# A change to a kernel

A Trainium2 kernel in raw Bass. Each change is traced through the code before it is run; then its result is given, and at the end why.

## The inputs

From the reference program:

~~~python
D_MODEL = 1024
BATCH = 1
SEQ = 1024
DEPTH = 2
DEC_BATCH = 8
DEC_SEQ = 1
PAST_LEN = 1024
PAGE_SIZE = 128
N_EVEN = (DEPTH + 1) // 2
N_ODD = DEPTH // 2
EPS = 1e-6
DN_HEADS = 4
DN_DK = 128
DN_DV = 128
DN_CONV = 4
DN_CHUNK = 64
SW_HEADS = 8
SW_KV_HEADS = 2
SW_GROUP = SW_HEADS // SW_KV_HEADS
SW_HD = 64
WINDOW = 128
GLA_HEADS = 4
GLA_DK = 128
GLA_DV = 256
GLA_RANK = 16
GLA_TAU = 16.0
GLA_CHUNK = 64
D_FF = 4 * D_MODEL
DN_QK = DN_HEADS * DN_DK
DN_V = DN_HEADS * DN_DV
DN_CONV_CH = 2 * DN_QK + DN_V
SW_Q = SW_HEADS * SW_HD
SW_KV = SW_KV_HEADS * SW_HD
EVEN_IN = DN_CONV_CH + DN_V + 2 * DN_HEADS + SW_Q + 2 * SW_KV
EVEN_MIX = DN_V + SW_Q
GLA_QK = GLA_HEADS * GLA_DK
GLA_V = GLA_HEADS * GLA_DV
ODD_IN = 2 * GLA_QK + 2 * GLA_V + GLA_RANK
kernel_name = "hybrid_deltanet_swa_gla_step"
_drawn_inputs = setup_inputs
def setup_inputs(seed: int = 0) -> dict:
    key = jax.random.key(seed)
    ks = iter(jax.random.split(key, 32))
    nrm = lambda shape, s: jax.random.normal(next(ks), shape, jnp.float32) * s
    return {
        "x_prompt": nrm((BATCH, SEQ, D_MODEL), 1.0),
        "x_sample": nrm((DEC_BATCH, DEC_SEQ, D_MODEL), 1.0),
        "state_dn": nrm((N_EVEN, DEC_BATCH, DN_HEADS, DN_DK, DN_DV), 0.1),
        "state_dn_conv": nrm((N_EVEN, DEC_BATCH, DN_CONV - 1, DN_CONV_CH), 1.0),
        "cache_swa_k": nrm((N_EVEN, DEC_BATCH, WINDOW, SW_KV_HEADS, SW_HD), 1.0),
        "cache_swa_v": nrm((N_EVEN, DEC_BATCH, WINDOW, SW_KV_HEADS, SW_HD), 1.0),
        "state_gla": nrm((N_ODD, DEC_BATCH, GLA_HEADS, GLA_DK, GLA_DV), 0.3),
        "norm_mix": 1.0 + nrm((DEPTH, D_MODEL), 0.02),
        "norm_mlp": 1.0 + nrm((DEPTH, D_MODEL), 0.02),
        "norm_final": 1.0 + nrm((D_MODEL,), 0.02),
        "even_w_in": nrm((N_EVEN, D_MODEL, EVEN_IN), D_MODEL ** -0.5),
        "dn_conv_w": nrm((N_EVEN, DN_CONV, DN_CONV_CH), DN_CONV ** -0.5),
        "dn_a_log": jnp.log(jax.random.uniform(next(ks), (N_EVEN, DN_HEADS), jnp.float32, 1.0, 16.0)),
        "dn_dt_bias": nrm((N_EVEN, DN_HEADS), 0.1),
        "dn_norm": 1.0 + nrm((N_EVEN, DN_DV), 0.02),
        "sw_sinks": nrm((N_EVEN, SW_HEADS), 0.5),
        "even_w_out": nrm((N_EVEN, EVEN_MIX, D_MODEL), EVEN_MIX ** -0.5),
        "gla_w_in": nrm((N_ODD, D_MODEL, ODD_IN), D_MODEL ** -0.5),
        "gla_w_gate_up": nrm((N_ODD, GLA_RANK, GLA_QK), GLA_RANK ** -0.5),
        "gla_b_gate": nrm((N_ODD, GLA_QK), 0.1),
        "gla_norm": 1.0 + nrm((N_ODD, GLA_DV), 0.02),
        "gla_w_out": nrm((N_ODD, GLA_V, D_MODEL), GLA_V ** -0.5),
        "mlp_w_up": nrm((DEPTH, D_MODEL, D_FF), D_MODEL ** -0.5),
        "mlp_w_down": nrm((DEPTH, D_FF, D_MODEL), D_FF ** -0.5),
    }
def setup_inputs(seed=0):
    import zlib
    import numpy as np
    out = dict(_drawn_inputs(seed))
    spreads = {}
    factors = {'norm_final': 8.147,
     'dn_norm': 5.963,
     'sw_sinks': 5.642,
     'gla_norm': 26.822,
     'norm_mlp': 2.699}
    for name, (base, spread) in spreads.items():
        noise = np.random.default_rng([zlib.crc32(name.encode()), seed]).standard_normal(out[name].shape)
        drawn = base * np.exp(spread * noise) if base else spread * noise
        out[name] = __import__('jax').numpy.asarray(drawn.astype(out[name].dtype))
    for name, factor in factors.items():
        out[name] = (out[name] * factor).astype(out[name].dtype)
    return out
~~~

## The kernel

This version passes the check below. Parts that the changes do not touch are left out, as marked.

~~~python
import concourse.bass as bass
from concourse import mybir
from contextlib import ExitStack
from dataclasses import dataclass
F32 = mybir.dt.float32
F32R = mybir.dt.float32r
U32 = mybir.dt.uint32
ALU = mybir.AluOpType
ACT = mybir.ActivationFunctionType
AX = mybir.AxisListType
P = 128
D = 1024
# ... lines 13 to 17 left out
HEADS = 4
# ... lines 19 to 29 left out
GDV = 256
# ... lines 31 to 71 left out
    def at(self, turn, name):
        return turn * len(self.names) + self.place[name]
# ... lines 74 to 107 left out
def make_plan(c):
# ... lines 109 to 124 left out
    def projection(half, layer, norm):
        c.first["proj", layer, half.name] = n["g"]
        if layer == 0:
            for slot, t0 in ((T_Q, 0), (T_K, 4), (T_V, 8)):
                for t in range(4):
                    tile(half, 0, "conv", t0 + t, cols_view(even, (t0 + t) * P), slot=slot + t, norm=norm,
# ... lines 131 to 195 left out
    c.before = {}
# ... lines 197 to 204 left out
def make(nc, es, ins, outs):
# ... lines 206 to 208 left out
    def at(name, shape, offset, dt=F32):
        return nc.alloc_sbuf_tensor_at(name, shape, dt, offset=offset)
# ... lines 211 to 214 left out
    c.at, c.sem = at, sem
    c.counted = {}
    def marks(name, names):
        if name not in c.counted:
            c.counted[name] = Marks(sem(name), names)
        return c.counted[name]
    c.marks = marks
# ... lines 222 to 235 left out
    c.gates = take("gate_consts", [8, 4])
# ... lines 237 to 255 left out
    c.ps = es.enter_context(nc.psum_tensor("ps", [P, 8, 512], F32))
# ... lines 257 to 282 left out
    bank = 2 * ((tile.g if g is None else g) % 2)
# ... lines 284 to 292 left out
    at, owed = -1, 0
# ... lines 294 to 317 left out
def setup_buffers(c):
    at = c.slot_at["b"](0)
    c.rows = c.at("prompt_rows", [P, NB, D], at)
# ... lines 321 to 326 left out
    (c.consts, c.turned, c.placed, c.gated) = map(c.sem, ("consts", "rows_turned", "rows_placed", "gates_made"))
def setup_sync(c, sp):
# ... lines 329 to 350 left out
    sp.dma_start(c.gates[0:4, 1:2], ins["dn_dt_bias"].rearrange("e h -> h e")).then_inc(c.gates_in, 16)
    sp.dma_start(c.gates[0:4, 2:3], ins["dn_a_log"].rearrange("e h -> h e")).then_inc(c.gates_in, 16)
    sp.dma_start(c.sinks[:], ins["sw_sinks"].rearrange("e h -> (e h)").partition_broadcast(P)).then_inc(c.gates_in, 16)
SETUP_CONSTS = 7
def setup_gpsimd(c, pool):
# ... lines 356 to 359 left out
    g.memset(c.gates[:], -1.0).then_inc(c.consts, 1)
    pool.wait_ge(c.consts, 4)
    g.memset(c.gates[0:4, 0:1], 1.0).then_inc(c.consts, 1)
    g.memset(c.gates[:, 1:2], 0.0).then_inc(c.consts, 1)
# ... lines 364 to 390 left out
def setup_tensor(c, pe):
# ... lines 392 to 394 left out
    c.nc.tensor.transpose(c.ps[:, 3, 0:V_ROWS], c.vrows[:], c.ident[0:V_ROWS, 0:V_ROWS]).then_inc(c.turned, 1)
    turn_rows(c, pe, 1)
def turn_rows(c, pe, k):
# ... lines 398 to 401 left out
        last = c.nc.tensor.transpose(c.ps[:, 4 + k % 4, b * P:(b + 1) * P], c.rows[:, b, k * P:(k + 1) * P], c.ident[:])
    last.then_inc(c.turned, 1)
# ... lines 404 to 408 left out
def setup_vector(c, dve):
    place_rows(c, dve, 0)
    dve.wait_ge(c.turned, 2)
    c.nc.vector.tensor_copy(c.vcols[:, 0:V_ROWS], c.ps[:, 3, 0:V_ROWS]).then_inc(c.placed, 1)
    split_lower(c, dve, c.nc.vector, c.tiles[0])
def place_rows(c, dve, k):
    dve.wait_ge(c.turned, k + 2 if k else 1)
# ... lines 416 to 485 left out
        bank, slot = 2 * (g % 2), g % 2
# ... lines 487 to 522 left out
        last = c.nc.tensor.matmul(c.ps[:, 2 * ((g + 1) % 2) + i, 0:half.width], c.ones[:], sums_buffer(c, norm)[:, half.cols(i)],
                                  start=True, stop=True)
# ... lines 525 to 527 left out
    bank = 2 * ((g + 1) % 2)
# ... lines 529 to 779 left out
        self.T = c.marks("late_turned", "x0 x1 x2 x3 x4 x5 x6 x7 s b")
        self.S = c.marks("late_placed", "x0 x1 x2 x3 x4 x5 x6 x7 s b")
        self.paces = [3] * 10
    def tensor(self, pe):
        c, t, S = self.c, self.c.nc.tensor, self.S
# ... lines 785 to 808 left out
        c, a, T = self.c, self.c.nc.scalar.activation, self.T
# ... lines 810 to 828 left out
class Turn:
    def __init__(self, marks, turn):
        self.marks, self.turn = marks, turn
    def __call__(self, name):
        return self.marks.done(self.turn, name)
    def at(self, name):
        return self.marks.sem, self.marks.at(self.turn, name)
class DeltaGates(Phase):
    def __init__(self, c, half, area, need):
        self.c, self.half, self.need = c, half, need
        n = half.n
        self.y, self.t1, self.mask = area("gate_in", [8, n]), area("gate_tmp", [8, n]), area("chunk_mask", [8, n])
        self.sq, self.r = area("unit_squares", [P, HEADS, n]), area("unit_factor", [P, n])
        turn = half.index
        self.T = Turn(c.marks("unit_by_tensor", "sum0 " + " ".join(f"wide{i}" for i in range(HEADS)) + " sum1 "
                              + " ".join(f"wide{i + HEADS}" for i in range(HEADS))), turn)
        self.S = Turn(c.marks("gate_by_scalar", "exp ln l0 e0 l1 e1"), turn)
        self.V = Turn(c.marks("gate_by_vector", "y low soft decay sum " + " ".join(f"u{i}" for i in range(8))), turn)
        self.G = Turn(c.marks("gate_by_gpsimd", "mask0 mask1 " + " ".join(f"s{i}" for i in range(8))), turn)
# ... lines 848 to 856 left out
        rows = self.c.proj[self.half.name][:, T_AB, :]
# ... lines 858 to 882 left out
    def tensor(self, pe):
# ... lines 884 to 888 left out
        for group in range(2):
# ... lines 890 to 902 left out
            for turn in range(half.pieces):
                pe.wait_ge(*self.S.at(f"e{group}"))
                for i in self.round(group, turn):
# ... lines 906 to 912 left out
                    last.then_inc(*self.T(f"wide{i}"))
# ... lines 914 to 920 left out
        c, half, bank = self.c, self.half, self.bank(i)
        return c.ps[:, bank, 0:half.width] if half.pieces == 1 else c.ps[:, bank:bank + 2, 0:half.width]
    def scalar(self, act):
# ... lines 924 to 926 left out
        else:
            act.wait_ge(c.gates_in, 48)
            a(c.gates[0:4, 2:3], c.gates[0:4, 2:3], ACT.Exp).then_inc(c.gated, 1)
        yield
        act.wait_ge(*self.V.at("low"))
        a(self.t1[:], self.t1[:], ACT.Exp).then_inc(*self.S("exp"))
        act.wait_ge(*self.S.at("exp"))
        a(self.t1[:], self.t1[:], ACT.Ln, bias=c.ones[0:8, 0:1]).then_inc(*self.S("ln"))
# ... lines 935 to 949 left out
    def vector(self, dve):
        c, v, half = self.c, self.c.nc.vector, self.half
        rows = c.proj[half.name][:, T_AB, :]
        y, t1, gs = self.y, self.t1, c.gates
# ... lines 954 to 963 left out
        v.scalar_tensor_tensor(out=t1[:], in0=y[:], scalar=-1.0, in1=y[:], op0=ALU.mult, op1=ALU.min
# ... lines 965 to 968 left out
        v.scalar_tensor_tensor(out=y[:], in0=y[:], scalar=0.0, in1=t1[:], op0=ALU.max, op1=ALU.add
# ... lines 970 to 977 left out
        for group in range(2):
            for turn in range(half.pieces):
                for i in self.round(group, turn):
                    dve.wait_ge(*self.T.at(f"wide{i}"))
# ... lines 982 to 1006 left out
class Delta(Phase):
    def __init__(self, c, half, area):
# ... lines 1009 to 1022 left out
        self.T = c.marks("delta_by_tensor", "cols g beta kn vn qk kk " + " ".join(f"x{n} y{n}" for n in levels)
                         + " ks v o d")
        self.S = c.marks("delta_by_scalar", "cols ecols egb bb dec rest " + " ".join(f"x{n}" for n in range(1, TOP))
                         + " x5 diagonal x6 v o")
        self.V = c.marks("delta_by_vector", "beg diff el rest att decb mt blocks part0 t0 n0 kdc vb "
                         + " ".join(f"inv{n}" for n in range(1, TOP)) + " first0 first1 t5 t6 past left s")
# ... lines 1029 to 1041 left out
    def gpsimd(self, pool):
        c, g, half = self.c, self.c.nc.gpsimd, self.half
        T, S, V = self.T, self.S, self.V
# ... lines 1045 to 1051 left out
        for b in half.blocks:
            did = Turn(self.G, b)
# ... lines 1054 to 1069 left out
    def tensor(self, pe):
        c, t, half = self.c, self.c.nc.tensor, self.half
        S, V, G = self.S, self.V, self.G
        proj = c.proj[half.name]
        A, B, C, E = (heads(c.ps[:, n, :]) for n in range(4, 8))
        rows = proj[:, T_AB, :]
# ... lines 1076 to 1081 left out
        for b in half.blocks:
            tok, did = half.tokens(b), Turn(self.T, b)
# ... lines 1084 to 1131 left out
        c, t, V = self.c, self.c.nc.tensor, self.V
# ... lines 1133 to 1177 left out
    def scalar(self, act):
        c, a, half = self.c, self.c.nc.scalar.activation, self.half
        T, V = self.T, self.V
        A, B, C, E = (heads(c.ps[:, n, :]) for n in range(4, 8))
        c.delta_gates[half.name].over(act)
        for b in half.blocks:
            tok, did = half.tokens(b), Turn(self.S, b)
# ... lines 1185 to 1223 left out
    def vector(self, dve):
        c, v, half = self.c, self.c.nc.vector, self.half
        T, S, G = self.T, self.S, self.G
# ... lines 1227 to 1239 left out
        for b in half.blocks:
            did, at = Turn(self.V, b), self.V
# ... lines 1242 to 1260 left out
            v.tensor_tensor(self.mt[:], A, self.dec[:], ALU.mult).then_inc(*did("mt"))
            dve.wait_ge(at.sem, at.at(b, "mt"))
            for blk in BLOCKS:
                last = v.tensor_copy(self.md[blk], self.mt[blk, :, blk])
            last.then_inc(*did("blocks"))
            yield
            dve.wait_ge(at.sem, at.at(b, "blocks"))
            v.tensor_tensor(self.xs[:], self.md[:], c.block_masks[:, 0].unsqueeze(1).to_broadcast(flat), ALU.mult
                            ).then_inc(*did("part0"))
            dve.wait_ge(at.sem, at.at(b, "part0"))
            v.tensor_tensor(self.tb[:, 1], self.xs[:], c.block_eye[:].unsqueeze(1).to_broadcast(flat), ALU.add
                            ).then_inc(*did("t0"))
            dve.wait_ge(at.sem, at.at(b, "t0"))
            v.transpose(self.tb[:, 0].rearrange("p h n -> p (h n)"), self.tb[:, 1].rearrange("p h n -> p (h n)")
                        ).then_inc(*did("n0"))
            dve.wait_ge(T.sem, T.at(b, "kn"))
            dve.wait_ge(S.sem, S.at(b, "rest"))
            v.tensor_tensor(self.kdc[:], C, per_head(self.rest[:]), ALU.mult).then_inc(*did("kdc"))
            yield
            for level in range(1, LEVELS):
                Y = self.banks(c, level)[1]
                by_block = Y[:, 0:2 * HEADS * BLK].rearrange("p (a h n) -> p a h n", a=2, h=HEADS)
                if level == 1:
                    dve.wait_ge(T.sem, T.at(b, "vn"))
                    v.tensor_tensor(self.vb[:], E, per_head(self.ecols[:, HEADS:2 * HEADS]), ALU.mult).then_inc(*did("vb"))
                yield
                if level == TOP:
                    dve.wait_ge(at.sem, at.at(b, f"inv{level - 1}"))
                    for blk in BLOCKS[0:2]:
                        last = v.tensor_copy(self.tn[blk, :, blk], self.tb[blk, 0])
                    last.then_inc(*did("first0"))
                dve.wait_ge(T.sem, T.at(b, f"y{level}"))
                if level < TOP:
                    dve.wait_ge(at.sem, at.at(b, f"inv{level - 1}" if level > 1 else "n0"))
                    v.tensor_tensor(self.tb[:], self.tb[:], by_block, ALU.add).then_inc(*did(f"inv{level}"))
                elif level == TOP:
                    first, second = BLOCKS[0:2]
                    v.tensor_copy(self.tn[second, :, first], by_block[second, 0]).then_inc(*did("first1"))
                    for early, late in runs(level):
                        last = v.tensor_copy(self.tt[early, :, late], by_block[early, 1])
                    last.then_inc(*did("t5"))
                else:
                    early, late = runs(level)[0]
                    v.tensor_copy(self.tt[early, :, late], Y[early, 0:HEADS * RUN].rearrange("p (h n) -> p h n", h=HEADS)
                                  ).then_inc(*did("t6"))
                yield
            dve.wait_ge(T.sem, T.at(b, "ks"))
            dve.wait_ge(at.sem, at.at(b, "vb"))
            v.tensor_tensor(self.past[:], A, per_head(self.beg[:]), ALU.mult).then_inc(*did("past"))
            dve.wait_ge(at.sem, at.at(b, "past"))
            v.tensor_tensor(self.vb[:], self.vb[:], self.past[:], ALU.subtract).then_inc(*did("left"))
            yield
            yield
            dve.wait_ge(T.sem, T.at(b, "d"))
            if b:
                dve.wait_ge(at.sem, at.at(b - 1, "s"))
            for h in range(HEADS):
                last = v.scalar_tensor_tensor(out=self.state[:, h], in0=self.state[:, h], scalar=self.el[:, h:h + 1],
                                              in1=E[:, h], op0=ALU.mult, op1=ALU.add)
            last.then_inc(*did("s"))
            yield
    def sync(self, sp):
        c = self.c
        if self.half is SECOND:
            for _ in range(len(self.paces) - 1):
                yield
            sp.wait_ge(self.V.sem, self.V.end(NB - 1))
            sp.dma_start(c.outs["p_state_dn"].rearrange("e b h k v -> k (e b h) v"), self.state[:]
                         ).then_inc(c.delta_stored, 16)
            yield
class DeltaSamples(Phase):
    def __init__(self, c, area):
        self.c, self.need = c, 0
        U = DEC * HEADS
        self.states = area("states", [P, U, P])
        self.ee, self.dots = area("gates", [P, 8, DEC]), area("qk_dots", [P, HEADS, DEC])
        self.both = area("products", [P, DEC, HEADS, 2])
        self.prod, self.tmp = (area(n, [P, HEADS, DEC]) for n in ("qk", "tmp"))
        self.own = area("own_columns", [P, DEC, HEADS, BLK])
        self.v_cols, self.v_rows, self.gathered = area("v_cols", [P, HEADS, BLK]), area("v_rows", [P, P]), area("gathered", [P, P])
# ... lines 1341 to 1347 stand in the diff
        self.loaded, self.stored, self.tail_stored = c.sem("ds_loaded"), c.sem("ds_stored"), c.sem("ds_tail_stored")
        self.paces = [4] * (5 + DEC)
    def over(self, eng):
        eng.wait_ge(*self.T.at("wide7"))
        eng.wait_ge(*self.S.at("decay7"))
        eng.wait_ge(*self.V.at("new7"))
    def sync(self, sp):
        c = self.c
        c.delta["b"].over(sp)
        sp.dma_start(self.states[:], c.ins["state_dn"].rearrange("e b h k v -> k (e b h) v")).then_inc(self.loaded, 16)
        old = c.ins["state_dn_conv"].rearrange("e b i c -> (e b) i c")
        conv_out = c.outs["s_state_dn_conv"].rearrange("e b i c -> (e b) i c")
        sp.dma_start(conv_out[:, 0:HALO - 1, :], old[:, 1:HALO, :]).then_inc(self.tail_stored, 16)
        yield
        yield
        yield
        sp.wait_ge(*self.S.at("t2"))
        sp.dma_start(c.outs["p_state_dn_conv"].rearrange("e b i c -> (e b i) c"),
                     self.tails[0:HALO].rearrange("p t n -> p (t n)")).then_inc(self.tail_stored, 16)
        sp.dma_start(conv_out[:, HALO - 1, :], self.tails[HALO:].rearrange("p t n -> p (t n)")
                     ).then_inc(self.tail_stored, 16)
        yield
        yield
        for b in range(DEC):
            sp.wait_ge(*self.V.at(f"new{b}"))
            sp.dma_start(c.outs["s_state_dn"].rearrange("e b h k v -> k (e b) h v")[:, b],
                         self.states[:, b * HEADS:(b + 1) * HEADS, :]).then_inc(self.stored, 16)
            yield
    def tensor(self, pe):
        c, t = self.c, self.c.nc.tensor
        proj = c.proj["b"]
        past = slice(SECOND.prompt, SECOND.n)
        c.delta["b"].over(pe)
        for r in range(8):
            one = c.ident[0:8, r:r + 1].to_broadcast([8, P])
            last = t.matmul(c.ps[:, 4, r * DEC:(r + 1) * DEC], one, proj[0:8, T_AB, past], start=True, stop=True)
        last.then_inc(*self.T("gates"))
        yield
        pe.wait_ge(*self.V.at("prod"))
        pe.wait_ge(*self.S.at("gates"))
        t.matmul(c.ps[:, 4, 64:64 + HEADS * DEC], c.ones[:], self.prod[:], start=True, stop=True).then_inc(*self.T("dots"))
        pe.wait_ge(c.halo_kept, 13 + 24)
        for g3 in range(3):
            for n in range(4):
                last = t.transpose(c.ps[0:HALO + DEC, 5 + g3, n * P:(n + 1) * P], c.tail[:, 4 * g3 + n, :], c.ident[:])
            last.then_inc(*self.T(f"t{g3}"))
        yield
        pe.wait_ge(self.loaded, 16)
        pe.wait_ge(*self.V.at("dots"))
        for b in range(DEC):
            for h, blk in enumerate(BLOCKS):
                last = t.matmul(c.ps[blk, 4, P:2 * P], self.own[:, b, h], self.states[:, b * HEADS + h], start=b == 0,
                                stop=b == DEC - 1)
        last.then_inc(*self.T("mult"))
        yield
        pe.wait_ge(*self.S.at("gathered"))
        t.transpose(c.ps[:, 4, 2 * P:3 * P], self.gathered[:], c.ident[:]).then_inc(*self.T("turned"))
        yield
        pe.wait_ge(*self.V.at("vnew"))
        t.transpose(c.ps[:, 4, 3 * P:4 * P], self.v_cols[:].rearrange("p h n -> p (h n)"), c.ident[:]
                    ).then_inc(*self.T("rows"))
# ... lines 1409 to 1427 stand in the diff
        act.wait_ge(*self.T.at("gates"))
        a(self.ee[:], c.ps[:, 4, 0:64], ACT.Exp).then_inc(*self.S("gates"))
        yield
        for g3 in range(3):
            act.wait_ge(*self.T.at(f"t{g3}"))
            a(self.tails[:, 4 * g3:4 * g3 + 4], c.ps[0:HALO + DEC, 5 + g3, :], ACT.Copy).then_inc(*self.S(f"t{g3}"))
        yield
        act.wait_ge(*self.T.at("mult"))
        a(self.gathered[:], c.ps[:, 4, P:2 * P], ACT.Copy).then_inc(*self.S("gathered"))
        yield
        yield
        act.wait_ge(*self.T.at("rows"))
        a(self.v_rows[:], c.ps[:, 4, 3 * P:4 * P], ACT.Copy).then_inc(*self.S("rows"))
        yield
        act.wait_ge(*self.S.at("gates"))
        for b in range(DEC):
            for h in range(HEADS):
                u = b * HEADS + h
                last = a(self.states[:, u], self.states[:, u], ACT.Copy, scale=self.ee[:, h, b:b + 1])
            last.then_inc(*self.S(f"decay{b}"))
            yield
    def vector(self, dve):
        c, v = self.c, self.c.nc.vector
        proj = c.proj["b"]
        past = slice(SECOND.prompt, SECOND.n)
        q, k, x = (proj[:, s:s + HEADS, past] for s in (T_Q, T_K, T_V))
        eg, beta = self.ee[:, 0:HEADS], self.ee[:, HEADS:2 * HEADS]
        by_head = self.both[:].rearrange("p b h n -> p n h b")
        did = self.V
        c.delta["b"].over(dve)
        v.memset(self.own[:], 0.0)
        v.memset(self.v_cols[:], 0.0).then_inc(*did("zero"))
        v.tensor_tensor(self.prod[:], q, k, ALU.mult).then_inc(*did("prod"))
        dve.wait_ge(*did.at("zero"))
        for b in range(DEC):
            both = proj[:, T_Q:T_K + HEADS, SECOND.prompt + b].rearrange("p (n h) -> p n h", h=HEADS)[:, 0:3:2]
            last = v.tensor_copy(self.own[:, b, :, b:b + DEC + 1:DEC].rearrange("p h n -> p n h"), both)
        last.then_inc(*did("own"))
        yield
        dve.wait_ge(*self.T.at("dots"))
        v.tensor_copy(self.dots[:], c.ps[:, 4, 64:64 + HEADS * DEC].rearrange("p (h b) -> p h b", h=HEADS)
                      ).then_inc(*did("dots"))
        yield
        yield
        dve.wait_ge(*self.T.at("turned"))
        turned = c.ps[:, 4, 2 * P:3 * P].rearrange("p (h c) -> p h c", h=HEADS)[:, :, 0:2 * DEC]
        v.tensor_copy(by_head, turned.rearrange("p h (n b) -> p n h b", n=2)).then_inc(*did("both"))
        dve.wait_ge(*self.S.at("gates"))
        dve.wait_ge(*did.at("both"))
        v.tensor_tensor(self.tmp[:], by_head[:, 1], eg, ALU.mult).then_inc(*did("e"))
        dve.wait_ge(*did.at("e"))
        v.tensor_tensor(self.vnew, x, self.tmp[:], ALU.subtract).then_inc(*did("v"))
        dve.wait_ge(*did.at("v"))
        v.tensor_tensor(self.vnew, self.vnew, beta, ALU.mult).then_inc(*did("vnew"))
        v.tensor_tensor(self.tmp[:], by_head[:, 0], eg, ALU.mult).then_inc(*did("eq"))
        dve.wait_ge(*did.at("eq"))
        v.tensor_tensor(self.prod[:], self.vnew, self.dots[:], ALU.mult).then_inc(*did("dv"))
        dve.wait_ge(*did.at("dv"))
        v.tensor_tensor(q, self.tmp[:], self.prod[:], ALU.add).then_inc(*did("o"))
        yield
        yield
        for b in range(DEC):
            dve.wait_ge(*self.T.at(f"wide{b}"))
            dve.wait_ge(*self.S.at(f"decay{b}"))
            for h in range(HEADS):
                u = b * HEADS + h
                last = v.scalar_tensor_tensor(out=self.states[:, u], in0=self.wide(b, h),
                                              scalar=k[:, h, b:b + 1], in1=self.states[:, u], op0=ALU.mult, op1=ALU.add)
            last.then_inc(*did(f"new{b}"))
            yield
W2 = 2 * P
class Window(Phase):
    def __init__(self, c, half, area, need):
        self.c, self.half, self.need = c, half, need
        self.kx, self.vn = c.window_keys, c.window_values
        self.rel = area("distance", [P, W2])
        self.sc = [area(f"scores{i}", [P, SWH, W2]) for i in range(2)]
        self.pt = [area(f"probs{i}", [P, SWH // 2, 2, P]) for i in range(2)]
        self.mx, self.nm, self.sums, self.es, self.rd = (area(n, [P, SWH]) for n in (
            "max", "minus_max", "sums", "sink_exp", "rden"))
        self.kr = area("k_rows", [P, P]) if half is SECOND else None
        self.T = c.marks("window_by_tensor", "sc0 sc2 sc1 sc3 vt")
        self.T2 = c.marks("window_turned_by_tensor", "tr0 tr1 tr2 tr3 o")
        self.S = c.marks("window_by_scalar", "k0 k1 k2 exp0 exp1 es")
        self.S2 = c.marks("window_taken_by_scalar", "p0 p1 p2 p3 o")
        self.V = c.marks("window_by_vector", "b0 b2 b1 b3 max mx nm es vn sums rd sc0 sc1")
# ... lines 1514 to 1537 left out
    def gpsimd(self, pool):
        c, g, turn = self.c, self.c.nc.gpsimd, self.half.index
        did = Turn(self.G, turn)
# ... lines 1541 to 1558 left out
        T, T2, S, S2, V = self.T, self.T2, self.S, self.S2, self.V
# ... lines 1560 to 1612 left out
        last = half.blocks[-1]
# ... lines 1614 to 1625 left out
    def scalar(self, act):
        c, a, half = self.c, self.c.nc.scalar.activation, self.half
        T, T2, V = self.T, self.T2, self.V
# ... lines 1629 to 1642 left out
        for b, past in self.turns():
            tok, slot, did, sc = half.tokens(b), b % 2, Turn(self.S, b), self.sc[b % 2]
# ... lines 1645 to 1678 left out
    def vector(self, dve):
        c, v, half = self.c, self.c.nc.vector, self.half
        T, T2, S = self.T, self.T2, self.S
# ... lines 1682 to 1685 left out
        for b, past in self.turns():
            slot, did, at, sc = b % 2, Turn(self.V, b), self.V, self.sc[b % 2]
            lo = P if b == 0 else 0
            yield
            dve.wait_ge(*Turn(self.G, half.index).at("early"))
# ... lines 1691 to 1734 left out
        c, V = self.c, self.V
# ... lines 1736 to 1745 left out
class WindowSamples(Phase):
    def __init__(self, c, area):
# ... lines 1748 to 1757 left out
        self.T = Turn(c.marks("ws_by_tensor", "new k0 k1 scores probs o"), 0)
        self.S = Turn(c.marks("ws_by_scalar", "new own k0 k1 exp es pt"), 0)
        self.V = Turn(c.marks("ws_by_vector", "q0 q1 q2 q3 b0 b1 s0 s1 max mx es sub sums add rd sc o0 o1 o2 o3"), 0)
        self.G = Turn(c.marks("ws_by_gpsimd", "rel zero own " + " ".join(f"slope{i}" for i in range(J * G))), 0)
# ... lines 1762 to 1770 left out
    def sync(self, sp):
# ... lines 1772 to 1779 left out
        for name in ("cache_swa_k", "cache_swa_v"):
            old, new = (a.rearrange("e b w g d -> (e b) (w g d)") for a in (c.ins[name], c.outs["s_" + name]))
            sp.dma_start(new[:, 0:P * P - P].rearrange("b (x y) -> x b y", x=16),
                         old[:, P:P * P].rearrange("b (x y) -> x b y", x=16)).then_inc(self.stored, 16)
        sp.wait_ge(*self.S.at("new"))
# ... lines 1785 to 1807 left out
    def tensor(self, pe):
# ... lines 1809 to 1813 left out
        last.then_inc(*self.T("new"))
# ... lines 1815 to 1846 left out
    def scalar(self, act):
# ... lines 1848 to 1850 left out
        act.wait_ge(*self.T.at("new"))
        a(self.news[:], c.ps[0:DEC, 4, 0:2 * P].rearrange("p (n d) -> p n d", n=2), ACT.Copy).then_inc(*self.S("new"))
# ... lines 1853 to 1908 left out
        v.tensor_tensor(sums[:], sums[:], es[:], ALU.add).then_inc(*did("add"))
# ... lines 1910 to 2069 left out
class GlaGates(Phase):
    def __init__(self, c, half, logs, area, need):
# ... lines 2072 to 2074 left out
        self.y, self.t1, self.mask = area("gate", [P, 2, n]), area("gate_exp", [P, 2, n]), area("chunk_mask", [P, n])
        hs = range(HEADS)
        turn = half.index
        self.T = Turn(c.marks("gg_by_tensor", " ".join(f"p{h}" for h in hs)), turn)
        self.S = Turn(c.marks("gg_by_scalar", " ".join(f"e{h} l{h}" for h in hs)), turn)
        self.V = Turn(c.marks("gg_by_vector", "y0 low0 y1 low1 min0 sum0 y2 low2 min1 sum1 y3 low3 min2 sum2 min3 sum3"),
                      turn)
        self.G = Turn(c.marks("gg_by_gpsimd", "mask0 mask1"), turn)
# ... lines 2083 to 2105 left out
        rows = self.c.proj[self.half.name][:, G_D, :]
# ... lines 2107 to 2134 left out
    def scalar(self, act):
# ... lines 2136 to 2138 left out
        for h in range(HEADS):
            e = self.t1[:, h % 2]
# ... lines 2141 to 2145 left out
    def vector(self, dve):
# ... lines 2147 to 2150 left out
        def start(h):
            yy, e = self.y[:, h % 2], self.t1[:, h % 2]
# ... lines 2153 to 2162 left out
        def end(h):
            yy, e = self.y[:, h % 2], self.t1[:, h % 2]
# ... lines 2165 to 2177 left out
class Gla(Phase):
    def __init__(self, c, half, logs, area):
# ... lines 2180 to 2188 left out
        self.T = c.marks("gla_by_tensor", "v0 v1 diag " + " ".join(f"p{n}" for n in lv) + " kt o d")
        self.S = c.marks("gla_by_scalar", "eg vn0 vn1 " + " ".join(f"e{n}" for n in range(LEVELS + 1)) + " kdn o0 o1")
        self.V = c.marks("gla_by_vector", "diag qeg e0 l0 " + " ".join(f"e{n} l{n} sel{n - 1}" for n in lv[1:])
                         + f" blocks kd sel{LEVELS - 1} s")
        self.G = c.marks("gla_by_gpsimd", " ".join(f"e{n} l{n}" for n in lv) + " left")
# ... lines 2194 to 2203 left out
    def gpsimd(self, pool):
        g, half, V = self.c.nc.gpsimd, self.half, self.V
        self.before(pool)
        for b in half.blocks:
            did = Turn(self.G, b)
# ... lines 2209 to 2226 left out
    def scalar(self, act):
        c, a, half = self.c, self.c.nc.scalar.activation, self.half
        T, V, G = self.T, self.V, self.G
        proj = c.proj[half.name]
        self.before(act)
        for b in half.blocks:
            tok, did = half.tokens(b), Turn(self.S, b)
# ... lines 2234 to 2252 left out
    def tensor(self, pe):
        c, t, half = self.c, self.c.nc.tensor, self.half
        S, V = self.S, self.V
        proj = c.proj[half.name]
        self.before(pe)
        for b in half.blocks:
            tok, did = half.tokens(b), Turn(self.T, b)
# ... lines 2260 to 2307 left out
            for h in range(HEADS):
                last = t.matmul(c.ps[:, 6 + h // 2, (h % 2) * GDV:(h % 2 + 1) * GDV], self.kdn[:, h],
                                self.vn[:, 2 * h:2 * h + 2], start=True, stop=True)
            last.then_inc(*did("d"))
            yield
    def vector(self, dve):
        c, v, half = self.c, self.c.nc.vector, self.half
        T, S = self.T, self.S
        proj = c.proj[half.name]
        self.before(dve)
        if half is FIRST:
            v.memset(self.state[:], 0.0).then_inc(c.gla_zeroed, 1)
        v.memset(self.att[:], 0.0).then_inc(self.cleared, 1)
        for b in half.blocks:
            tok, did, at = half.tokens(b), Turn(self.V, b), self.V
            q, k = proj[:, G_Q:G_Q + HEADS, tok], proj[:, G_K:G_K + HEADS, tok]
            dve.wait_ge(T.sem, T.at(b, "diag"))
            v.tensor_tensor(self.att_blocks[:], heads(c.ps[:, 6, 0:HEADS * BLK]),
                            c.block_eye[:].unsqueeze(1).to_broadcast([P, HEADS, BLK]), ALU.mult).then_inc(*did("diag"))
            dve.wait_ge(S.sem, S.at(b, "eg"))
            v.tensor_tensor(self.qeg[:], q, self.eg[:], ALU.mult).then_inc(*did("qeg"))
            yield
            def factors(level):
                w_e, w_l = early_late(self.w[level % 2][:], level)
                d_e, d_l = early_late(self.d[level % 2][:], level)
                dve.wait_ge(S.sem, S.at(b, f"e{level}"))
                if level >= 2:
                    dve.wait_ge(T.sem, T.at(b, f"p{level - 2}"))
                v.tensor_tensor(w_e, early_late(k, level)[0], d_e, ALU.mult).then_inc(*did(f"e{level}"))
                v.tensor_tensor(w_l, early_late(q, level)[1], d_l, ALU.mult).then_inc(*did(f"l{level}"))
            def select(level):
                dve.wait_ge(T.sem, T.at(b, f"p{level}"))
                dve.wait_ge(at.sem, at.at(b, f"sel{level - 1}" if level else "diag"))
                if level >= TOP:
                    dve.wait_ge(self.cleared, 1)
                    for early, late in runs(level):
                        last = v.tensor_copy(self.att[early, :, late], heads(c.ps[:, 7 - level % 2, :])[early, :, late])
                    last.then_inc(*did(f"sel{level}"))
                    return
                _, late = early_late(self.att_blocks[:], level)
                where = early_late_of(c.block_masks[:, level].bitcast(U32), level)[1]
                v.copy_predicated(late, where.unsqueeze(1).to_broadcast([P, HEADS, BLK // 2 ** (level + 1), 2 ** level]),
                                  joined(heads(c.ps[:, 7 - level % 2, 0:2 * BLK]), level)).then_inc(*did(f"sel{level}"))
            factors(0)
            yield
            for level in range(1, LEVELS):
                factors(level)
                select(level - 1)
                yield
            for blk in BLOCKS:
                last = v.tensor_copy(self.att[blk, :, blk], self.att_blocks[blk])
            last.then_inc(*did("blocks"))
            dve.wait_ge(S.sem, S.at(b, f"e{LEVELS}"))
            v.tensor_tensor(self.kd[:], k, self.d[LEVELS % 2][:], ALU.mult).then_inc(*did("kd"))
            select(LEVELS - 1)
            yield
            yield
            dve.wait_ge(T.sem, T.at(b, "d"))
            if b:
                dve.wait_ge(at.sem, at.at(b - 1, "s"))
            else:
                dve.wait_ge(c.gla_zeroed, 1)
            for h in range(HEADS):
                last = v.scalar_tensor_tensor(out=self.state[:, h], in0=self.state[:, h], scalar=self.eg[:, h, P - 1:P],
                                              in1=c.ps[:, 6 + h // 2, (h % 2) * GDV:(h % 2 + 1) * GDV],
                                              op0=ALU.mult, op1=ALU.add)
            last.then_inc(*did("s"))
            yield
    def sync(self, sp):
        c = self.c
        if self.half is SECOND:
            for _ in range(len(self.paces) - 1):
                yield
            sp.wait_ge(self.V.sem, self.V.end(NB - 1))
            sp.dma_start(c.outs["p_state_gla"].rearrange("o b h k v -> k (o b h) v"), self.state[:]
                         ).then_inc(c.gla_stored, 16)
            yield
class GlaSamples(Phase):
    def __init__(self, c, logs, area):
        self.c, self.need, self.logs = c, 0, logs
        self.states = area("states", [P, 2, 2 * HEADS, GDV])
        self.own = area("own_columns", [P, DEC, HEADS, BLK])
        self.v_cols, self.v_rows, self.gathered = (area("v_cols", [P, 2, HEADS, BLK]), area("v_rows", [P, 2, P]),
                                                   area("gathered", [P, 2, P]))
# ... lines 2392 to 2398 stand in the diff
        self.loaded = [c.sem(f"gs_loaded{i}") for i in range(2)]
        self.stored = [c.sem(f"gs_stored{i}") for i in range(2)]
        self.paces = [6] * (4 + DEC)
    def over(self, eng):
        eng.wait_ge(*self.T.at("turned"))
        eng.wait_ge(*self.S.at("gathered"))
        eng.wait_ge(*self.V.at("o"))
    def unit(self, b, h):
        return self.states[:, b // 2 % 2, (b % 2) * HEADS + h]
    def sync(self, sp):
        c = self.c
        c.gla["b"].over(sp)
        old = c.ins["state_gla"].rearrange("o b h k v -> k (o b) h v")
        new = c.outs["s_state_gla"].rearrange("o b h k v -> k (o b) h v")
        def load(part):
            for b in (2 * part, 2 * part + 1):
                sp.dma_start(self.states[:, part % 2, (b % 2) * HEADS:(b % 2 + 1) * HEADS], old[:, b]
                             ).then_inc(self.loaded[part % 2], 16)
        load(0)
        load(1)
        yield
        yield
        for b in range(DEC):
            part = b // 2
            if b % 2 and 1 <= part < DEC // 2 - 1:
                sp.wait_ge(self.stored[(part - 1) % 2], 32 * ((part - 1) // 2 + 1))
                load(part + 1)
            sp.wait_ge(*self.V.at(f"new{b}"))
            sp.dma_start(new[:, b], self.states[:, part % 2, (b % 2) * HEADS:(b % 2 + 1) * HEADS]
                         ).then_inc(self.stored[part % 2], 16)
            yield
    def tensor(self, pe):
        c, t = self.c, self.c.nc.tensor
        c.gla["b"].over(pe)
        pe.wait_ge(*self.V.at("prod"))
        t.matmul(c.ps[:, 5, 0:HEADS * DEC], c.ones[:], self.prod[:], start=True, stop=True).then_inc(*self.T("dots"))
        pe.wait_ge(*self.V.at("v"))
        for j in range(2):
            last = t.transpose(c.ps[:, 6, j * P:(j + 1) * P], self.v_cols[:, j].rearrange("p h n -> p (h n)"), c.ident[:])
        last.then_inc(*self.T("rows"))
        yield
        pe.wait_ge(*self.V.at("own"))
        pe.wait_ge(*self.V.at("dots"))
        pe.wait_ge(*self.S.at("rows"))
        yield
        for b in range(DEC):
            part = b // 2
            if b % 2 == 0:
                pe.wait_ge(self.loaded[part % 2], 32 * (part // 2 + 1))
                for b2 in (b, b + 1):
                    for h, blk in enumerate(BLOCKS):
                        last = t.matmul(c.ps[blk, 4, 0:GDV], self.own[:, b2, h], self.unit(b2, h), start=b2 == 0,
                                        stop=b2 == DEC - 1)
                last.then_inc(*self.T(f"m{part}"))
            if b:
# ... lines 2454 to 2465 stand in the diff
        for j in range(2):
            last = t.transpose(c.ps[:, 4, GDV + j * P:GDV + (j + 1) * P], self.gathered[:, j], c.ident[:])
# ... lines 2468 to 2475 stand in the diff
        a(self.eg[:], self.logs[:, :, SECOND.prompt:], ACT.Exp, scale=1.0 / TAU).then_inc(*self.S("eg"))
        yield
        act.wait_ge(*self.T.at("rows"))
        a(self.v_rows[:], c.ps[:, 6, 0:GDV].rearrange("p (j n) -> p j n", j=2), ACT.Copy).then_inc(*self.S("rows"))
        yield
        act.wait_ge(*self.S.at("eg"))
        for b in range(DEC):
            act.wait_ge(*self.T.at(f"m{b // 2}"))
            for h in range(HEADS):
                last = a(self.unit(b, h), self.unit(b, h), ACT.Copy, scale=self.eg[:, h, b:b + 1])
            last.then_inc(*self.S(f"decay{b}"))
            yield
        a(self.gathered[:], c.ps[:, 4, 0:GDV].rearrange("p (j n) -> p j n", j=2), ACT.Copy).then_inc(*self.S("gathered"))
        yield
    def vector(self, dve):
        c, v = self.c, self.c.nc.vector
        proj, past, did = c.proj["b"], slice(SECOND.prompt, SECOND.n), self.V
        q, k, x = (proj[:, s:s + n, past] for s, n in ((G_Q, HEADS), (G_K, HEADS), (G_V, 2 * HEADS)))
        c.gla["b"].over(dve)
        v.memset(self.own[:], 0.0)
        v.memset(self.v_cols[:], 0.0).then_inc(*did("zero"))
        dve.wait_ge(*did.at("zero"))
        v.tensor_copy(self.v_cols[:, :, :, 0:DEC].rearrange("p j h b -> p h j b"), x.rearrange("p (h j) b -> p h j b", j=2)
                      ).then_inc(*did("v"))
        v.tensor_tensor(self.prod[:], q, k, ALU.mult).then_inc(*did("prod"))
        dve.wait_ge(*self.S.at("eg"))
        v.tensor_tensor(self.qe[:], q, self.eg[:], ALU.mult).then_inc(*did("qe"))
        dve.wait_ge(*did.at("qe"))
        for b in range(DEC):
            last = v.tensor_copy(self.own[:, b, :, b], self.qe[:, :, b])
        last.then_inc(*did("own"))
        yield
        dve.wait_ge(*self.T.at("dots"))
        v.tensor_copy(self.dots[:], c.ps[:, 5, 0:HEADS * DEC].rearrange("p (h b) -> p h b", h=HEADS)
                      ).then_inc(*did("dots"))
        dve.wait_ge(*did.at("dots"))
        v.tensor_tensor(self.dv[:], x.rearrange("p (h a) b -> p h a b", a=2),
                        self.dots[:].unsqueeze(2).to_broadcast([P, HEADS, 2, DEC]), ALU.mult).then_inc(*did("dv"))
        yield
        for b in range(DEC):
            dve.wait_ge(*self.T.at(f"wide{b}"))
            dve.wait_ge(*self.S.at(f"decay{b}"))
            for h in range(HEADS):
                last = v.scalar_tensor_tensor(out=self.unit(b, h), in0=self.wide(b, h),
                                              scalar=k[:, h, b:b + 1], in1=self.unit(b, h), op0=ALU.mult, op1=ALU.add)
            last.then_inc(*did(f"new{b}"))
            yield
        yield
        dve.wait_ge(*did.at("dv"))
        dve.wait_ge(*self.T.at("turned"))
        turned = c.ps[:, 4, GDV:2 * GDV].rearrange("p (j h c) -> p j h c", j=2, h=HEADS)[:, :, :, 0:DEC]
        v.tensor_tensor(x.rearrange("p (h a) b -> p h a b", a=2), self.dv[:], turned.rearrange("p a h b -> p h a b"), ALU.add
                        ).then_inc(*did("o"))
        yield
class SecondResidual(Phase):
    opens = "odd_b"
    def __init__(self, c):
        self.c, self.need, self.paces = c, 0, [0]
    def sync(self, sp):
        c = self.c
        c.finish[1, "b"].over(sp)
        sp.wait_ge(c.gla_stored, 16)
        sp.wait_ge(c.x_stored, 64)
        sp.dma_start(c.x2[:], c.x_store["b"]).then_inc(c.x_back, 16)
        yield
class Final(Phase):
    def __init__(self, c, half, x, area, need):
        self.c, self.half, self.x, self.need = c, half, x, need
        self.norm = c.final[half.name]
        self.scale = area("scale", [P, half.n])
        self.y, self.rows = area("y", [P, 2, KT, P]), area("rows", [P, 2, D])
        self.parts = [(b, P) for b in half.blocks]
        self.T = c.marks("y_by_tensor", "t0 t1")
        self.S = c.marks("y_by_scalar", "r0 r1")
        self.V = c.marks("y_by_vector", "y")
        self.stored = [c.sem(f"y_stored{i}") for i in range(2)]
        self.paces = [6] * (len(self.parts) + 2)
    def over(self, eng):
        b = self.half.blocks[-1]
        eng.wait_ge(self.T.sem, self.T.end(b))
# ... lines 2556 to 2605 left out
class FinalTail(Phase):
    def __init__(self, c, x, area):
# ... lines 2608 to 2610 left out
        self.rows, self.own = area("rows", [P, self.nb, D]), area("own", [P, SECOND.n])
        self.sample_rows = area("sample_rows", [DEC, D])
        self.scale = area("row_scale", [P, self.nb + 1])
        self.T = Turn(c.marks("tail_by_tensor", "sums block0 block1 block2 samples left3 right3"), 0)
        self.S = Turn(c.marks("tail_by_scalar", "log exp row1 left3"), 0)
        self.V = Turn(c.marks("tail_by_vector", " ".join(f"y{t}" for t in range(KT)) + " total row0 row2 samples right3"), 0)
# ... lines 2617 to 2623 left out
        rows, bank = (P, self.bank(b)) if b < self.nb else (DEC, self.bank(0))
# ... lines 2625 to 2663 left out
        last = c.tiles[-1]
# ... lines 2665 to 2730 left out
def make_phases(c):
# ... lines 2732 to 2735 left out
    c.gla_state = c.at("gla_state", [P, HEADS, GDV], s0)
# ... lines 2737 to 2749 left out
        at = first["proj", 0, n]
# ... lines 2751 to 2756 left out
        through = [(a_at(T_K), a_at(T_V + HEADS))] if half is FIRST else []
# ... lines 2758 to 2765 left out
    def odd(half, more):
        n = half.name
        at = first["proj", 1, n]
        places = area(f"gla_{n}", 4096, more)
        logs = places("logs", [P, HEADS, half.n])
        c.gla_gates[n] = GlaGates(c, half, logs, places.passing("gates"), at + 1)
# ... lines 2772 to 2824 left out
OUTPUTS = [("y_prompt", (1, SEQ, D)), ("y_sample", (DEC, 1, D)), ("p_state_dn", (1, 1, HEADS, P, P)),
           ("p_state_dn_conv", (1, 1, CONV - 1, 3 * HEADS * P)), ("p_cache_swa_k", (1, 1, P, KVH, HD)),
           ("p_cache_swa_v", (1, 1, P, KVH, HD)), ("p_state_gla", (1, 1, HEADS, P, GDV)),
           ("s_state_dn", (1, DEC, HEADS, P, P)), ("s_state_dn_conv", (1, DEC, CONV - 1, 3 * HEADS * P)),
           ("s_cache_swa_k", (1, DEC, P, KVH, HD)), ("s_cache_swa_v", (1, DEC, P, KVH, HD)),
           ("s_state_gla", (1, DEC, HEADS, P, GDV))]
def kernel(**inputs):
# ... lines 2832 to 2836 left out
    ins = {name: nc.dram_tensor(name, a.shape, mybir.dt.from_np(a.dtype), kind="ExternalInput").ap()
           for name, a in arrays.items()}
    outs = {name: nc.dram_tensor("o_" + name, shape, F32, kind="ExternalOutput").ap() for name, shape in OUTPUTS}
# ... lines 2840 to 2842 left out
~~~

## The check

Each version is built for the chip and then run in the instruction-level simulator with its race detector on. The run must end, and the outputs must be finite and agree with the reference within bounds. A version can fail by a data race, a semaphore race, a deadlock, NaN or inf, wrong values, a read of memory that it has not written, or a refusal by the build. The simulator fills memory that was never written with NaN and refuses most reads of bytes that still belong to an earlier tile.

## Change 1, to the kernel above

~~~diff
--- before.py
+++ after.py
@@ -1341,7 +1341,7 @@
         self.vnew = self.v_cols[:, :, 0:DEC]
         self.tails = area("tails", [HALO + DEC, 12, P])
         bs = range(DEC)
-        self.T = Turn(c.marks("ds_by_tensor", "gates dots t0 t1 t2 mult turned rows " + " ".join(f"pair{b} wide{b}" for b in bs)), 0)
+        self.T = Turn(c.marks("ds_by_tensor", "gates dots t0 t1 t2 mult turned rows " + " ".join(f"wide{b}" for b in bs)), 0)
         self.S = Turn(c.marks("ds_by_scalar", "gates t0 t1 t2 gathered rows " + " ".join(f"decay{b}" for b in bs)), 0)
         self.V = Turn(c.marks("ds_by_vector", "zero prod own dots both e v vnew eq dv o "
                               + " ".join(f"new{b}" for b in bs)), 0)
@@ -1409,19 +1409,16 @@
         yield
         pe.wait_ge(*self.S.at("rows"))
         for b in range(DEC):
-            if b >= 2:
-                pe.wait_ge(*self.V.at(f"new{b - 2}"))
+            if b:
+                pe.wait_ge(*self.V.at(f"new{b - 1}"))
             for h, blk in enumerate(BLOCKS):
                 part, row = slice(blk.start, blk.start + DEC), blk.start + b
-                if h == 2:
-                    last.then_inc(*self.T(f"pair{b}"))
-                    pe.wait_ge(*self.T.at(f"pair{b}"))
                 last = t.matmul(self.wide(b, h), c.ident[part, row:row + 1].to_broadcast([DEC, P]), self.v_rows[part],
                                 start=True, stop=True)
             last.then_inc(*self.T(f"wide{b}"))
             yield
     def wide(self, b, h):
-        return self.c.ps[:, 4 + 2 * (b % 2) + h % 2, h // 2 * P:(h // 2 + 1) * P]
+        return self.c.ps[:, 4 + h, 0:P]
     def scalar(self, act):
         c, a = self.c, self.c.nc.scalar.activation
         c.delta["b"].over(act)
@@ -2392,7 +2389,7 @@
         self.eg, self.qe, self.prod, self.dots = (area(n, [P, HEADS, DEC]) for n in ("decay", "q_decayed", "qk", "dots"))
         self.dv = area("dots_v", [P, HEADS, 2, DEC])
         bs = range(DEC)
-        self.T = Turn(c.marks("gs_by_tensor", "dots rows " + " ".join("m%d " % (b // 2) * (b % 2 == 0) + f"head{b} wide{b}"
+        self.T = Turn(c.marks("gs_by_tensor", "dots rows " + " ".join("m%d " % (b // 2) * (b % 2 == 0) + f"wide{b}"
                                                                       for b in bs) + " turned"), 0)
         self.S = Turn(c.marks("gs_by_scalar", "eg rows " + " ".join(f"decay{b}" for b in bs) + " gathered"), 0)
         self.V = Turn(c.marks("gs_by_vector", "zero v prod qe own dots dv " + " ".join(f"new{b}" for b in bs) + " o"), 0)
@@ -2454,12 +2451,8 @@
                 pe.wait_ge(*self.V.at(f"new{b - 1}"))
             for h, blk in enumerate(BLOCKS):
                 part, row = slice(blk.start, blk.start + DEC), blk.start + b
-                if h == 3:
-                    pe.wait_ge(*self.T.at(f"head{b}"))
                 last = t.matmul(self.wide(b, h), c.ident[part, row:row + 1].to_broadcast([DEC, P]),
                                 self.v_rows[part].rearrange("p j n -> p (j n)"), start=True, stop=True)
-                if h == 0:
-                    last.then_inc(*self.T(f"head{b}"))
             last.then_inc(*self.T(f"wide{b}"))
             yield
         pe.wait_ge(*self.S.at("gathered"))
@@ -2468,8 +2461,7 @@
         last.then_inc(*self.T("turned"))
         yield
     def wide(self, b, h):
-        n = b * HEADS + h
-        return self.c.ps[:, 5 + n % 3, n // 3 % 2 * GDV:(n // 3 % 2 + 1) * GDV]
+        return self.c.ps[:, (5, 6, 7, 1)[h], 0:GDV]
     def scalar(self, act):
         c, a = self.c, self.c.nc.scalar.activation
         c.gla["b"].over(act)
~~~

### Trace

1. The diff, in order.
 - `DeltaSamples.T`: the `pair{b}` names leave `ds_by_tensor`, leaving 8 + 8 marks.
 - `DeltaSamples.tensor`: the wait on `new{b - 2}` from b = 2 becomes `new{b - 1}` from b = 1. The `pair` increment and its wait go.
 - `DeltaSamples.wide`: two heads per bank, alternating bank pairs, becomes bank 4 + h, columns 0:128.
 - `GlaSamples.T`: the `head{b}` names leave `gs_by_tensor`.
 - `GlaSamples.tensor`: the `head` wait before h = 3 and the increment after h = 0 go.
 - `GlaSamples.wide`: banks 5 + n % 3 with two column halves become banks 5, 6, 7, 1, columns 0:256.

2. Marks of `ds_by_tensor`. The increments in program order are `gates`, `dots`, `t0 t1 t2`, `mult`, `turned`, `rows`, then one `wide{b}` per trip. The names stand in the same order. With one mark per increment, `wide0` is the ninth and `wide7` the sixteenth. No printed line still uses `pair`. `over` waits for `wide7`, the last mark. The counts agree.

3. Marks of `gs_by_tensor`. The list is `dots rows m0 wide0 wide1 m1 wide2 wide3 m2 wide4 wide5 m3 wide6 wide7 turned`. The loop increments `m{part}` on even b before `wide{b}`, and `turned` after the loop. Trip 0 gives m0, wide0; trip 3 gives wide3 only; trip 6 gives m3, wide6; trip 7 gives wide7. The order agrees and no `head` use remains.

4. Do TensorE writes from different row tiles now meet in one bank of `DeltaSamples`? Contraction rows are `slice(blk.start, blk.start + DEC)`, so head h starts in row tile 32h. The Trainium skill's PSUM page says that different row tiles writing one bank × quadrant at once collide, and that software must order them. The old form put h and h + 2 in one bank, hence the `pair` wait. Now head 0 writes bank 4, head 1 bank 5, head 2 bank 6, head 3 bank 7. Within a trip no bank repeats. At trip 1, head 0 writes bank 4 again, after `new0`, which DVE posts after its wait on `wide0`. Removal of the `pair` wait is covered.

5. Do reads and writes meet on those banks? At trip b the PE waits for `new{b - 1}`, posted on the last of DVE's four reads of trip b - 1. DVE is strict FIFO, so its earlier three reads are behind it too. Trip 7 waits for `new6`. The old `b - 2` wait would be too weak now; the changed line supplies the needed one.

6. What held banks 4 to 7 before trip 0? Bank 4 held gates (read by ACT, mark `gates`), dots, mult (read into `gathered`), turned (read by DVE before `vnew`) and rows. The PE waits `S.at("rows")`, and ACT reads tails t0 to t2 in banks 5 to 7 and `gathered` before that mark. DVE's turned read precedes `vnew`, awaited before the `rows` transpose. The full-array `rows` transpose into bank 4 is complete too, since ACT waited for it. Nothing remains in flight there.

7. Can the tighter wait form a cycle? The PE reaches trip b at its step 5 + b. DVE has `own`, `dots`, an empty step, the turned group and an empty step, then trip b also at step 5 + b. ACT runs `decay{b}` at step 5 + b. So PE step 5 + b needs DVE step 4 + b, which needs PE and ACT step 4 + b. The dependency goes back by one step. Tile work between steps is issued on PE before that point as well; its driver is left out, but `GlaSamples` already holds the same b - 1 distance.

8. Row tiles in `GlaSamples`. Head 0 goes to bank 5, head 1 to 6, head 2 to 7, head 3 to 1. In the old form head 3 of a trip shared a bank with head 0, which needed `head{b}`. With four distinct banks the need goes. Trip b + 1 reuses banks after `new{b}`, kept as `if b:` with `new{b - 1}`. A 256-column fp32 output is 1024 bytes, half of a 2 KiB bank.

9. Older contents of banks 5 and 6. `dots` in bank 5 is read by DVE, and PE waits `V.at("dots")`. `rows` in bank 6 is read by ACT, and PE waits `S.at("rows")`. Bank 7 last belongs to `Gla`, ended by `c.gla["b"].over(pe)`. Bank 4 keeps the `m` accumulation and is no wide target, so an accumulating group there loses no `has_written` bits.

10. Bank 1 is the new one. Who else uses it? Tiles use `bank = 2 * (g % 2)`, and the norm sums `2 * ((g + 1) % 2) + i`, with i over the pieces of the half. So of these, bank 1 is touched only by base 0 with i = 1, that is, by a half with two pieces. `self.bank(i)` with `half.pieces == 1` shows that one half has one piece. The second carries 512 prompt tokens plus 8 samples, 520 columns, over one bank's 512; the first has 512 and fits one. Tiles of half a therefore use banks 0 and 2, and bank 1 is idle beside them.

11. Which tiles stream beside `GlaSamples`? The plan lines are left out. By data flow, b's layer-1 output tiles need the `o` of this phase, posted after `turned` and all wides, so they cannot precede it. Its q, k, v and gate-rank projection tiles come before `Gla` of b. The remaining b tiles could be the output-gate projection, eight 128-column tiles; four blocks of `Gla` b with around ten steps each lie before this phase, though their paces are not printed. The natural filler is then half a's output projection and MLP of layer 1, which leaves bank 1 alone.

12. Handover of bank 1. The last b projection tile with an even g was read out before a later tile could reuse its bank pair, provided the usual tile wait is in the omitted lines. After the phase, b's first tile writing bank 1 follows the `o` chain: DVE read `wide7` and posted `new7` before `o`. Other users such as `Final` have left-out bank lines; its tiles of a come after a's MLP. No printed line puts a second user there, but this rests on the schedule.

13. Operands: `scalar_tensor_tensor` takes one PSUM input, `self.wide`, with the states in SBUF, as needed by the one-PSUM-input rule. The shapes [128, 128] and [128, 256] are unchanged.

14. Weighing: marks, row tiles and reuse waits all close. The riskiest new access is head 3's write of bank 1 beside the tile stream; it closes on `2 * ((g + 1) % 2) + i` with one piece for half a, plus the data dependence of b's output tiles on `o`. If that fails, it would be a bank conflict or race. The forecast is a pass with that reservation.

Verdict before the run: it passes the check (chance of passing: 77 in 100).

### Result

The version passed the check. It also gave the right result on a Trainium2 chip.

## Why change 1 passed

A near version failed with a data race:

~~~text
PsumBankConflict: PSUM bank conflict (core 0): DVE READ(ps) and the earlier PE WRITE(ps) both use PSUM bank 4, partitions 0-31, and nothing orders them: the earlier instruction is PE instruction #5108 and engine DVE is only synchronized with PE instructions through #5095.
Prior Instruction I-15018 :  PE Matmult out=[dt.float32@ps_set+2176:[[4096, 128], [1, 128]]] in=[dt.float32@ds_v_rows_158_set:[[128, 8], [1, 128]], dt.float32@ident_49_set+1:[[128, 8], [0, 128]]] start_tensor_calc=True stop_tensor_calc=True tile_size=(32, 128) tile_position=(0, 0) 
[cut]
~~~

From that version to this one:

~~~diff
--- before.py
+++ after.py
@@ -1410,6 +1410,6 @@
         pe.wait_ge(*self.S.at("rows"))
         for b in range(DEC):
-            if b >= 2:
-                pe.wait_ge(*self.V.at(f"new{b - 2}"))
+            if b:
+                pe.wait_ge(*self.V.at(f"new{b - 1}"))
             for h, blk in enumerate(BLOCKS):
                 part, row = slice(blk.start, blk.start + DEC), blk.start + b
@@ -1419,5 +1419,5 @@
             yield
     def wide(self, b, h):
-        return self.c.ps[:, 4 + h, b % 2 * P:(b % 2 + 1) * P]
+        return self.c.ps[:, 4 + h, 0:P]
     def scalar(self, act):
         c, a = self.c, self.c.nc.scalar.activation
@@ -2448,6 +2448,6 @@
                                         stop=b2 == DEC - 1)
                 last.then_inc(*self.T(f"m{part}"))
-            if b >= 2:
-                pe.wait_ge(*self.V.at(f"new{b - 2}"))
+            if b:
+                pe.wait_ge(*self.V.at(f"new{b - 1}"))
             for h, blk in enumerate(BLOCKS):
                 part, row = slice(blk.start, blk.start + DEC), blk.start + b
@@ -2462,5 +2462,5 @@
         yield
     def wide(self, b, h):
-        return self.c.ps[:, (5, 6, 7, 1)[h], b % 2 * GDV:(b % 2 + 1) * GDV]
+        return self.c.ps[:, (5, 6, 7, 1)[h], 0:GDV]
     def scalar(self, act):
         c, a = self.c, self.c.nc.scalar.activation
~~~

The easiest place to break is bank reuse between samples. Each `wide(b, h)` now has one bank per head, so trip b writes the bank × quadrants that DVE reads for trip b - 1. The line that keeps this right is `pe.wait_ge(*self.V.at(f"new{b - 1}"))`: `new{b - 1}` is posted on DVE's last read of that trip, and DVE is strict FIFO.

The near version alternated column halves, `b % 2 * P`, and waited only for `new{b - 2}`. PE could then write trip b's half while DVE read the other half of the same bank. The message shows this: DVE READ(ps) against a PE write at bank 4, partitions 0-31, `tile_position=(0, 0)`, source `ds_v_rows`, 128 columns, so head 0 in `DeltaSamples`. The deciding rule is in the message and in the Trainium skill's PSUM page: collisions go by bank × quadrant, not by address.

The removed `pair` and `head` waits ordered different row tiles sharing a bank. Within a trip each head, and so each row tile, now has its own bank; across trips the `new{b - 1}` wait orders them. The `GlaSamples` form of the near version has the same gap; its failure is not run separately.

The trace in hindsight. The forecast was right. Steps 4 and 5 decided it: one bank per row tile, and the wait on `new{b - 1}`, with "The old `b - 2` wait would be too weak now", which the near version's run confirms.

Step 7 is right that "`GlaSamples` already holds the same b - 1 distance": its `new{b - 1}` wait is in the printed code. That is only an analogy for `DeltaSamples`, since it is a different phase. Step 7's own step count shows that no cycle forms between the phase's steps, and the run ended.

Steps 10 to 12 rest on left-out plan lines, and "the natural filler" in step 11 is a guess. The result settles that bank 1 is free of conflict in this schedule. Step 14 ranks bank 1 as riskiest; the run of the near version points to the reuse wait.

To carry over. When PSUM outputs are moved between banks or column halves, check that every write waits for all other engines' accesses to the same bank × quadrant, disjoint columns included, and that matmuls from different row tiles of one tiling mode either use different banks or quadrants or are ordered.
